# A change to a kernel

A Trainium2 kernel in Tile. Each change is traced through the code before it is run; then its result is given, and at the end why.

## The inputs

From the reference program:

~~~python
D_MODEL = 1024
BATCH = 1
SEQ = 512
DEPTH = 1
GRID_W = 64
CTX_LEN = 256
EPS = 1e-6
N_MOD = 6
HG_HEADS = 8
HG_DK = 128
HG_DV = 128
HG_WIDTH = HG_HEADS * HG_DK
HG_CHUNK = 32
CONV_WIDTH = D_MODEL
CONV_K = 3
N_HEADS = 16
N_KV_HEADS = 4
HEAD_DIM = 64
GQA_GROUP = N_HEADS // N_KV_HEADS
ATTN_WIDTH = N_HEADS * HEAD_DIM
KV_WIDTH = N_KV_HEADS * HEAD_DIM
Q_BLOCK = 128
ROPE_THETA = 10000.0
ATTN_SCALE = HEAD_DIM ** -0.5
N_BRANCHES = 3
IN_SPLITS = (HG_WIDTH,) * 5 + (CONV_WIDTH,) * 3 + (ATTN_WIDTH, KV_WIDTH, KV_WIDTH) + (D_MODEL,) * N_BRANCHES
IN_WIDTH = 5 * HG_WIDTH + 3 * CONV_WIDTH + ATTN_WIDTH + 2 * KV_WIDTH + N_BRANCHES * D_MODEL
N_EXPERTS = 16
EXPERT_FF = 1024
CAPACITY_FACTOR = 2
kernel_name = 'hybrid_diffusion_hgrn2_conv_gqa_ecmoe'
_drawn_inputs = setup_inputs
def setup_inputs(seed: int = 0) -> dict:
    key = jax.random.key(seed)
    ks = jax.random.split(key, 23)
    def nrm(k, shape, scale):
        return jax.random.normal(k, shape, jnp.float32) * scale
    return {
        'x': nrm(ks[0], (BATCH, SEQ, D_MODEL), 1.0),
        'c': nrm(ks[1], (BATCH, D_MODEL), 1.0),
        'ctx': nrm(ks[2], (BATCH, CTX_LEN, D_MODEL), 1.0),
        'c_ctx': nrm(ks[3], (D_MODEL,), 1.0),
        'ada_w': nrm(ks[4], (DEPTH, D_MODEL, N_MOD * D_MODEL), 0.5 * D_MODEL ** -0.5),
        'ada_b': nrm(ks[5], (DEPTH, N_MOD * D_MODEL), 0.02),
        'norm1_g': 1.0 + nrm(ks[6], (DEPTH, D_MODEL), 0.1),
        'norm2_g': 1.0 + nrm(ks[7], (DEPTH, D_MODEL), 0.1),
        'w_in': nrm(ks[8], (DEPTH, D_MODEL, IN_WIDTH), D_MODEL ** -0.5),
        'hg_lb_logits': nrm(ks[9], (DEPTH, 2, HG_WIDTH), 1.0),
        'hg_norm_g': 1.0 + nrm(ks[10], (DEPTH, HG_WIDTH), 0.1),
        'conv_w': nrm(ks[11], (DEPTH, CONV_K, CONV_WIDTH), CONV_K ** -0.5),
        'q_norm_g': 1.0 + nrm(ks[12], (DEPTH, HEAD_DIM), 0.1),
        'k_norm_g': 1.0 + nrm(ks[13], (DEPTH, HEAD_DIM), 0.1),
        'w_proj_a': nrm(ks[14], (DEPTH, HG_WIDTH, D_MODEL), HG_WIDTH ** -0.5),
        'w_proj_b': nrm(ks[15], (DEPTH, CONV_WIDTH, D_MODEL), CONV_WIDTH ** -0.5),
        'w_proj_c': nrm(ks[16], (DEPTH, ATTN_WIDTH, D_MODEL), ATTN_WIDTH ** -0.5),
        'w_out': nrm(ks[17], (DEPTH, D_MODEL, D_MODEL), D_MODEL ** -0.5),
        'router_w': nrm(ks[18], (DEPTH, D_MODEL, N_EXPERTS), D_MODEL ** -0.5),
        'w_gate': nrm(ks[19], (DEPTH, N_EXPERTS, D_MODEL, EXPERT_FF), D_MODEL ** -0.5),
        'w_up': nrm(ks[20], (DEPTH, N_EXPERTS, D_MODEL, EXPERT_FF), D_MODEL ** -0.5),
        'w_down': nrm(ks[21], (DEPTH, N_EXPERTS, EXPERT_FF, D_MODEL), EXPERT_FF ** -0.5),
        'final_norm_g': 1.0 + nrm(ks[22], (D_MODEL,), 0.1),
    }
def setup_inputs(seed=0):
    import zlib
    import numpy as np
    out = dict(_drawn_inputs(seed))
    spreads = {}
    factors = {'ctx': 7.296,
     'c_ctx': 3.165,
     'norm2_g': 3.078,
     'hg_norm_g': 4.908,
     'q_norm_g': 8.0,
     'k_norm_g': 8.0}
    for name, (base, spread) in spreads.items():
        noise = np.random.default_rng([zlib.crc32(name.encode()), seed]).standard_normal(out[name].shape)
        drawn = base * np.exp(spread * noise) if base else spread * noise
        out[name] = jnp.asarray(drawn.astype(out[name].dtype))
    for name, factor in factors.items():
        out[name] = (out[name] * factor).astype(out[name].dtype)
    return out
~~~

## The kernel

This version passes the check below. Parts that the changes do not touch are left out, as marked.

~~~python
from contextlib import ExitStack
import numpy as np
import concourse.bass as bass
import concourse.tile as tile
from concourse import mybir
F32 = mybir.dt.float32
F32R = mybir.dt.float32r
U8 = mybir.dt.uint8
AF = mybir.ActivationFunctionType
OP = mybir.AluOpType
AX = mybir.AxisListType
PSUM = bass.MemoryType.PSUM
D = 1024
S = 512
CT = 256
NT = CT + S
KC = D // 128
HEADS = 8
EPS = 1e-6
W_Q, W_ZF, W_ZB, W_I, W_G, W_P5, W_P6, W_P7 = (i * 1024 for i in range(8))
W_AQ = 8192
W_AK = 9216
W_AV = 9472
W_GATE = 9728
NE = 16
CAP = 64
RING = 17
RA = 7
RB = 15
class Stop(Exception):
    pass
def body(tc, x, ctx, cvec, ada_w, ada_b, n1g, n2g, hgn, convw, qg, kg, fng, w_in, w_pa, w_pb, w_pc, w_out,
         router, w_gate, w_up, w_down, ident_d, masks_d, cos_d, sin_d, iota_d, out, dbg=None, stop=None, es=None):
    nc = tc.nc
    act, dve, pool, pe, sp = nc.scalar, nc.vector, nc.gpsimd, nc.tensor, nc.sync
    dbg = dbg or {}
    def opn(name, side="left", space=None, bufs=1, **kw):
        e = ExitStack()
        if space is None:
            p = e.enter_context(tc.tile_pool(name=name, bufs=bufs, side=side, **kw))
        else:
            p = e.enter_context(tc.tile_pool(name=name, bufs=bufs, space=space, **kw))
        es.push(lambda *a, e=e: e.close())
        return p, e
    def dump(name, src):
        if name in dbg:
            sp.dma_start(dbg[name], src)
    const, const_e = opn("const")
    ident = const.tile([128, 128], F32, name="ident")
    identr = const.tile([128, 128], F32R, name="identr")
    eps = const.tile([128, 1], F32, name="eps")
    ones = const.tile([128, 128], F32, name="ones")
    gac = const.tile([128, KC], F32, name="gac")
    gfc = const.tile([128, KC], F32, name="gfc")
    masks = const.tile([128, 8, 128], U8, name="masks")
    iota = const.tile([128, 64], F32, name="iota")
    vecs = const.tile([128, 8, 8], F32, name="vecs")
    ab = const.tile([128, 2, 2, 8], F32, name="ab")
    ab2 = const.tile([128, 2, 8], F32, name="ab2")
    modT = const.tile([128, 4, 4, 2], F32, name="modT")
    rt = const.tile([128, KC, NE], F32, name="rt")
    ps, ps_e = opn("ps", space=PSUM, bufs=2)
    def split(hi, lo, src):
        act.activation(hi, src, AF.Copy)
        dve.tensor_sub(lo, src, hi)
    sp.dma_start(ident, ident_d)
    act.dma_start(vecs[:, 0], n1g)
    act.dma_start(vecs[:, 1], n2g)
# ... lines 69 to 71 left out
    dve.memset(ones, 1.0)
    dve.tensor_copy(identr, ident)
    ws, ws_e = opn("ws", bufs=2)
    oTp, oT_e = opn("oTp")
    oK = oTp.tile([128, 4, D], F32, name="oK")
    sso = oTp.tile([128, HEADS, 4], F32, name="sso")
    hlp, hl_e = opn("hlp")
    hH = hlp.tile([128, KC, S], F32R, name="hH")
    hL = hlp.tile([128, KC, S], F32R, name="hL")
    hcp, hc_e = opn("hcp")
    cH = hcp.tile([128, KC, CT], F32R, name="cH")
    cL = hcp.tile([128, KC, CT], F32R, name="cL")
    st, st_e = opn("st", side="right")
    cs = st.tile([128, KC, 2], F32, name="cs")
    sp.dma_start(cs, cvec)
    sc = const.tile([128, KC, 32], F32, name="sc")
    dve.memset(sc, 0.0)
    sg0 = st.tile([128, KC, 2], F32, name="sg0")
    act.activation(sg0, cs, AF.Sigmoid)
    dve.tensor_mul(sc[:, :, 0:2], cs, sg0)
    xin = st.tile([128, 6, D], F32, name="xin")
# ... lines 93 to 96 left out
    def ada_start(g, tmp, psum, tag):
        adab = tmp.tile([128, 512], F32, name="adab")
        dve.memset(adab, 0.0)
        for j in range(4):
            for r in range(2):
                act.dma_start(adab[32 * j + r:32 * j + r + 1], ada_b[:, g, j])
        return g, adab, psum.tile([128, 512], F32, name=tag)
    def ada_step(job, k, w):
        g, adab, p = job
        sp.dma_start(w, ada_w[k * 128:(k + 1) * 128, g * 2048:(g + 1) * 2048])
        for j in range(4):
            pe.matmul(p[32 * j:32 * j + 32], sc[:, k], w[:, j * 512:(j + 1) * 512],
                      start=k == 0, stop=k == KC - 1)
    def ada_end(job, tmp):
        g, adab, p = job
        m = tmp.tile([128, 512], F32, name=f"mod{g}")
        dve.tensor_add(m, p, adab)
        pt = ps.tile([128, 4, 128], F32, name="d")
        for c in range(4):
            pe.transpose(pt[:, c], m[:, c * 128:(c + 1) * 128], ident)
        dve.tensor_copy(modT, pt.rearrange("p c (j r) -> p c j r", r=32)[:, :, :, 0:2])
        return m
    def wraw():
        return ws.tile([128, 2048], F32, name="raw", bufs=3)
    ss = st.tile([128, 6], F32, name="ss")
    xnT = st.tile([128, KC, NT], F32, name="xnT")
    for t in range(6):
        junk = st.tile([128, D], F32, name="junk")
        act.activation(junk, xin[:, t], AF.Square, accum_out=ss[:, t:t + 1])
    act.activation(ss, ss, AF.Sqrt, scale=1.0 / D, bias=eps)
    dve.reciprocal(ss, ss)
    for t in range(6):
        dve.tensor_scalar(xin[:, t], xin[:, t], ss[:, t:t + 1], None, op0=OP.mult)
    pst, pst_e = opn("pst", space=PSUM, bufs=4)
    for k in range(KC):
        for t0, n in ((0, 2), (2, 4)):
            pt = pst.tile([128, 4, 128], F32, name="pt")
            for t in range(n):
                pe.transpose(pt[:, t], xin[:, t0 + t, k * 128:(k + 1) * 128], ident)
            dve.tensor_copy(xnT[:, k, t0 * 128:(t0 + n) * 128], pt[:, 0:n].rearrange("p t c -> p (t c)"))
    pst_e.close()
    mkf = st.tile([128, 8, 128], F32, name="mkf")
    turn = [0]
    def adaw():
        turn[0] ^= 1
        return st.tile([128, 2048], F32, name="adaw", bufs=2) if turn[0] else wraw()
    job = ada_start(0, st, ps, "d")
    for k in range(KC):
        ada_step(job, k, adaw())
    ada_end(job, st)
    for r in range(2):
# ... lines 148 to 150 left out
        a_v = ab[:, r, 0].rearrange("p (j c) -> p j c", j=2)
        dve.scalar_tensor_tensor(a_v, sc_v, 1.0, g_v, op0=OP.add, op1=OP.mult)
        dve.tensor_copy(ab[:, r, 1].rearrange("p (j c) -> p j c", j=2), sh_v)
    for k in range(KC):
        for hi, lo, o, n, r in ((cH, cL, 0, CT, 1), (hH, hL, CT, S, 0)):
            hf = st.tile([128, S], F32, name="hf", bufs=2)
            dve.tensor_scalar(hf[:, :n], xnT[:, k, o:o + n], ab[:, r, 0, k:k + 1], ab[:, r, 1, k:k + 1],
                              op0=OP.mult, op1=OP.add)
            split(hi[:, k], lo[:, k], hf[:, :n])
    first = [None]
    def small_loads():
        sp.dma_start(mkf, masks_d)
        sp.dma_start(iota, iota_d)
        sp.dma_start(rt, router)
        pool.tensor_copy(masks, mkf)
    last_w = [None]
    def wblock(src, c0):
        raw = ws.tile([128, KC, 256], F32, name="raw", bufs=3)
        last_w[0] = sp.dma_start(raw, src[:, c0:c0 + 256].rearrange("(k p) n -> p k n", p=128))
        wh = ws.tile([128, KC, 256], F32R, name="wh")
        wl = ws.tile([128, KC, 256], F32R, name="wl")
        split(wh, wl, raw)
        return wh, wl
    def mm3(p, lh, ll, rh, rl):
        for k in range(KC):
            pe.matmul(p, lh(k), rh(k), start=k == 0, stop=False)
            pe.matmul(p, lh(k), rl(k), start=False, stop=False)
            pe.matmul(p, ll(k), rh(k), start=False, stop=k == KC - 1)
    def cols(w, i):
        return (lambda k: w[0][:, k, i * 128:(i + 1) * 128]), (lambda k: w[1][:, k, i * 128:(i + 1) * 128])
    def lat_T(w, i, act_h=None, act_l=None):
        p = ps.tile([128, 512], F32, name="d")
        a, b = act_h if act_h is not None else hH, act_l if act_l is not None else hL
        mm3(p, *cols(w, i), lambda k: a[:, k], lambda k: b[:, k])
        return p
    def ctx_T(w, i):
        p = ps.tile([128, 512], F32, name="d")
        mm3(p[:, :CT], *cols(w, i), lambda k: cH[:, k], lambda k: cL[:, k])
        return p
    def tok(w, t, p):
        h, l, o = (cH, cL, t * 128) if t < 2 else (hH, hL, (t - 2) * 128)
        mm3(p, lambda k: h[:, k, o:o + 128], lambda k: l[:, k, o:o + 128],
            lambda k: w[0][:, k], lambda k: w[1][:, k])
    first[0] = wblock(w_in, W_I)
    small_loads()
    st_e.close()
    if stop == "A":
        dump("hH", hH.bitcast(F32)); dump("hL", hL.bitcast(F32)); dump("cH", cH.bitcast(F32))
        raise Stop
    bp, b_e = opn("bp", side="right", reuse_waits="tile")
    bT = bp.tile([128, KC, S], F32, name="bT")
    hg, hg_e = opn("hg", side="right", reuse_waits="tile")
    pc, pc_e = opn("pc", space=PSUM, bufs=3)
    def hgrn_head(h, v, tt, kk, qq, qs):
        A = hg.tile([128, 4, 128], F32, name="A", bufs=2)
        ksum = hg.tile([128, S + 2], F32, name="kc", bufs=2)[:, 0:S]
        pool.tensor_add(ksum, kk[:, 0, CT:], kk[:, 1, CT:])
        p = pc.tile([128, 4, 128], F32, name="lv")
        for c in range(4):
            s = slice(c * 128, (c + 1) * 128)
            pe.matmul(p[:, c], ksum[:, s], qs[:, s], start=True, stop=True)
        act.activation(A, p, AF.Copy)
        W = S
        qo = qq.offset
        for lv in range(7):
            m = 1 << lv
            def pairs(ap):
                return ap.rearrange("p (n two m) -> p n two m", two=2, m=m)
            kc = hg.tile([128, S + 2], F32, name="kc", bufs=2)[:, 0:S]
            act.activation(pairs(kc),
                           bass.AP(tensor=kk.tensor, offset=kk.offset + CT,
                                   ap=[list(kk.ap[0]), [2 * m, S // (2 * m)], [NT + m, 2], [1, m]]), AF.Copy)
            p = pc.tile([128, 4, 128], F32, name="lv")
            for c in range(4):
                q_mix = bass.AP(tensor=qq.tensor, offset=qo + c * 128,
                                ap=[list(qq.ap[0]), [2 * m, 64 // m], [W + m, 2], [1, m]])
                pe.matmul(p[:, c], kc[:, c * 128:(c + 1) * 128], q_mix, start=True, stop=True)
            dve.copy_predicated(A, masks[:, lv:lv + 1].to_broadcast([128, 4, 128]), p)
            tf, tb = pairs(tt[:, 0]), pairs(tt[:, 1])
            n2 = NT // (2 * m)
            nq = S // (2 * m)
            nx = CT // (2 * m)
            kf, kb = pairs(kk[:, 0]), pairs(kk[:, 1])
            qb, qf = pairs(qq[:, 0]), pairs(qq[:, 1])
            dve.tensor_mul(qf[:, :, 1], qf[:, :, 1], tf[:, nx:, 0, 0:1].to_broadcast([128, nq, m]))
            dve.tensor_mul(qb[:, :, 0], qb[:, :, 0], tb[:, nx:, 1, 0:1].to_broadcast([128, nq, m]))
            dve.tensor_mul(kf[:, :, 0], kf[:, :, 0], tf[:, :, 1, 0:1].to_broadcast([128, n2, m]))
            pool.tensor_mul(kb[:, :, 1], kb[:, :, 1], tb[:, :, 0, 0:1].to_broadcast([128, n2, m]))
            ta = tt.rearrange("p d (n two m) -> p (d n) two m", two=2, m=m)
            dve.tensor_mul(ta[:, :, 0, 0:1], ta[:, :, 0, 0:1], ta[:, :, 1, 0:1])
        order = [(0, 0), (0, 1), (0, 2), (0, 3), (0, 4), (1, 1), (1, 0), (1, 5), (1, 4), (1, 3)]
        state = {}
        cur = {0: None, 1: None}
        for i0 in (0, 5):
            for j0, n in ((0, 4), (4, 1)):
                seg = order[i0 + j0:i0 + j0 + n]
                pk = pc.tile([128, 4, 128], F32, name="mi")
                for i, (d, c) in enumerate(seg):
                    pe.transpose(pk[:, i], kk[:, d, c * 128:(c + 1) * 128], ident)
                kt = hg.tile([128, 4, 128], F32, name="kt", bufs=1)
                act.activation(kt[:, :n], pk[:, :n], AF.Copy)
                pv = pc.tile([128, 4, 128], F32, name="mi")
                for i, (d, c) in enumerate(seg):
                    pe.matmul(pv[:, i], kt[:, i], v[:, c], start=True, stop=True)
                for i, (d, c) in enumerate(seg):
                    sn = hg.tile([128, 128], F32, name=f"S{d}", bufs=5)
# ... lines 257 to 264 left out
        po = pc.tile([128, 4, 128], F32, name="mi")
# ... lines 266 to 271 left out
        for c in range(4):
            jk = hg.tile([128, 128], F32, name="jk")
            act.activation(jk, po[:, c], AF.Square, accum_out=sso[:, h, c:c + 1])
    for r in range(4):
        w = first[0] or wblock(w_in, W_I + r * 256)
        first[0] = None
        vs = [hg.tile([128, 6, 128], F32, name="v", bufs=3) for _ in range(2)]
        if r:
            for t in range(0, 6, 2):
                p = ps.tile([128, 2, 256], F32, name="d")
                tok(w, t, p[:, 0])
                tok(w, t + 1, p[:, 1])
                for i in range(2):
                    act.activation(vs[i][:, t:t + 2], p[:, :, i * 128:i * 128 + 128], AF.Copy)
        else:
            pt = [pc.tile([128, 512], F32, name="mi") for _ in range(3)] + \
                 [pc.tile([128, 512], F32, name="lv") for _ in range(3)]
            for k in range(KC):
                for t in range(6):
                    h_, l_, o = (cH, cL, t * 128) if t < 2 else (hH, hL, (t - 2) * 128)
                    hs, ls = h_[:, k, o:o + 128], l_[:, k, o:o + 128]
                    q = pt[t][:, :256]
                    pe.matmul(q, hs, w[0][:, k], start=k == 0, stop=False)
                    pe.matmul(q, hs, w[1][:, k], start=False, stop=False)
                    pe.matmul(q, ls, w[0][:, k], start=False, stop=k == KC - 1)
            for t in range(6):
                for i in range(2):
                    act.activation(vs[i][:, t], pt[t][:, i * 128:i * 128 + 128], AF.Copy)
        hd = []
        for i in range(2):
            tt = hg.tile([128, 2, NT], F32, name="tt", bufs=3)
            kk = hg.tile([128, 2, NT], F32, name="kk", bufs=3)
            qq = hg.tile([128, 2, S], F32, name="qq", bufs=3)
            hd.append((tt, kk, qq))
        for d, c0 in ((0, W_ZF), (1, W_ZB)):
            w = wblock(w_in, c0 + r * 256)
            for i in range(2):
                tt, kk, qq = hd[i]
                p = lat_T(w, i)
                act.activation(tt[:, d, CT:], p, AF.Sigmoid)
                act.activation(kk[:, d, CT:], p, AF.Sigmoid, scale=-1.0)
                p = ctx_T(w, i)
                act.activation(tt[:, d, :CT], p[:, :CT], AF.Sigmoid)
                act.activation(kk[:, d, :CT], p[:, :CT], AF.Sigmoid, scale=-1.0)
        w = wblock(w_in, W_Q + r * 256)
        for i in range(2):
            tt, kk, qq = hd[i]
            p = lat_T(w, i)
            qs = hg.tile([128, S], F32, name="qs", bufs=1)
            act.activation(qs, p, AF.Copy)
            dve.tensor_mul(qq[:, 1], qs, tt[:, 0, CT:])
            dve.tensor_mul(qq[:, 0], qs, tt[:, 1, CT:])
            hgrn_head(2 * r + i, vs[i], tt, kk, qq, qs)
    act.activation(sso, sso, AF.Sqrt, scale=1.0 / 128, bias=eps)
    dve.reciprocal(sso, sso)
    def conv(i, tmp, tag):
        w6 = wblock(w_in, W_P6 + i * 256)
        for c in range(2):
            p = lat_T(w6, c)
            act.activation(bT[:, 2 * i + c], p, AF.Copy)
        w7 = wblock(w_in, W_P7 + i * 256)
        for c in range(2):
            k = 2 * i + c
            p = lat_T(w7, c)
            u = tmp.tile([128, S + 2], F32, name=tag, bufs=2)
            pool.memset(u[:, 0:1], 0.0)
            pool.memset(u[:, S + 1:S + 2], 0.0)
            dve.tensor_mul(u[:, 1:S + 1], p, bT[:, k])
            dve.tensor_scalar(bT[:, k], u[:, 0:S], vecs[:, 3, k:k + 1], None, op0=OP.mult)
            for j in (1, 2):
                dve.scalar_tensor_tensor(bT[:, k], u[:, j:j + S], vecs[:, 3 + j, k:k + 1], bT[:, k],
                                         op0=OP.mult, op1=OP.add)
        w5 = wblock(w_in, W_P5 + i * 256)
        for c in range(2):
            p = lat_T(w5, c)
            dve.tensor_mul(bT[:, 2 * i + c], p, bT[:, 2 * i + c])
    conv(0, hg, "kc")
    conv(1, hg, "kc")
# ... lines 350 to 355 left out
    cT = cb.tile([128, KC, S], F32, name="cT")
    kv, kv_e = opn("kv", side="right", reuse_waits="tile")
    kn = kv.tile([128, 6, 4, 64], F32, name="kn")
    va = kv.tile([128, 6, 256], F32, name="va")
    ropeq = kv.tile([128, 4, 4, 32], F32, name="ropeq")
    ropek = kv.tile([128, 4, 4, 32], F32, name="ropek")
    gk = kv.tile([128, 64], F32, name="gk")
    kt_, kt_e = opn("ktmp", side="right", reuse_waits="tile")
    cst = kt_.tile([128, 2, 4, 32], F32, name="cst")
    gq = kt_.tile([128, 64], F32, name="gq")
    act.dma_start(cst[:, 0], cos_d)
    act.dma_start(cst[:, 1], sin_d)
    act.dma_start(gq, bass.AP(tensor=qg.tensor, offset=qg.offset, ap=[[0, 128], [1, 64]]))
    act.dma_start(gk, bass.AP(tensor=kg.tensor, offset=kg.offset, ap=[[0, 128], [1, 64]]))
    dve.tensor_scalar(gq, gq, 0.125, None, op0=OP.mult)
    for tab, g in ((ropeq, gq), (ropek, gk)):
        for i, (cs_i, par) in enumerate(((0, 0), (1, 1), (1, 0), (0, 1))):
            dve.tensor_mul(tab[:, i], cst[:, cs_i], g[:, None, par::2].to_broadcast([128, 4, 32]))
    w = wblock(w_in, W_AK)
    kf = kt_.tile([128, 6, 4, 64], F32, name="kf")
    ssk = kt_.tile([128, 6, 4], F32, name="ssk")
    for t in range(0, 6, 2):
        p = ps.tile([128, 2, 256], F32, name="d")
        tok(w, t, p[:, 0])
        tok(w, t + 1, p[:, 1])
        act.activation(kf[:, t:t + 2].rearrange("p t h d -> p t (h d)"), p, AF.Copy)
        sq = kt_.tile([128, 2, 4, 64], F32, name="sq", bufs=2)
        act.activation(sq.rearrange("p t h d -> p t (h d)"), p, AF.Square)
        dve.tensor_reduce(ssk[:, t:t + 2], sq, axis=AX.X, op=OP.add)
    act.activation(ssk, ssk, AF.Sqrt, scale=1.0 / 64, bias=eps)
    dve.reciprocal(ssk, ssk)
    def rope(out_v, in_v, tab, nt, tmp, nh=4):
        shape = [128, nt, nh, 32]
        x1, x2 = in_v[:, :, :, 0::2], in_v[:, :, :, 1::2]
        tb = [tab[:, i][:, :, None, :].to_broadcast(shape) for i in range(4)]
        ta = [tmp.tile(shape, F32, name=f"rope{i}") for i in range(4)]
        dve.tensor_mul(ta[0], x1, tb[0])
        pool.tensor_mul(ta[1], x2, tb[1])
        dve.tensor_sub(out_v[:, :, :, 0:32], ta[0], ta[1])
        dve.tensor_mul(ta[2], x1, tb[2])
        pool.tensor_mul(ta[3], x2, tb[3])
        dve.tensor_add(out_v[:, :, :, 32:64], ta[2], ta[3])
    dve.tensor_mul(kf, kf, ssk[:, :, :, None].to_broadcast([128, 6, 4, 64]))
    for par in range(2):
        dve.tensor_mul(kn[:, 0:2, :, par * 32:par * 32 + 32], kf[:, 0:2, :, par::2],
                       gk[:, None, None, par::2].to_broadcast([128, 2, 4, 32]))
    rope(kn[:, 2:6], kf[:, 2:6], ropek, 4, kt_)
    w = wblock(w_in, W_AV)
    for t in range(0, 6, 2):
        p = ps.tile([128, 2, 256], F32, name="d")
        tok(w, t, p[:, 0])
        tok(w, t + 1, p[:, 1])
        act.activation(va[:, t:t + 2], p, AF.Copy)
    kt_e.close()
    hc_e.close()
    at, at_e = opn("at", side="right", reuse_waits="tile")
    psc, psc_e = opn("psc", space=PSUM, bufs=2)
    for g in range(4):
        kst = at.tile([128, 2, NT], F32R, name="kst")
        for t0 in (0, 3):
            ksp = at.tile([128, 3, 2, 128], F32R, name="spl", bufs=2)
            src = kn[:, t0:t0 + 3, g, :]
            for r in range(2):
                act.activation(ksp[:, :, 0, r * 64:r * 64 + 64], src, AF.Copy)
                dve.tensor_sub(ksp[:, :, 1, r * 64:r * 64 + 64], src, ksp[:, :, 0, 0:64])
            for hl in range(2):
                p = psc.tile([128, 4, 128], F32R, name="tp")
                for t in range(3):
                    pe.transpose(p[:, t], ksp[:, t, hl], identr)
                act.activation(kst[:, hl, t0 * 128:(t0 + 3) * 128],
                               p[:, 0:3].rearrange("p t c -> p (t c)").bitcast(F32), AF.Copy)
        w = wblock(w_in, W_AQ + g * 256)
        qst = at.tile([128, 4, S], F32R, name="qst")
        for half in range(2):
            p = ps.tile([128, 2, 256], F32, name="d")
            tok(w, 2 + 2 * half, p[:, 0])
            tok(w, 3 + 2 * half, p[:, 1])
            qf = at.tile([128, 2, 4, 64], F32, name="qf")
            act.activation(qf.rearrange("p t h d -> p t (h d)"), p, AF.Copy)
            sq = at.tile([128, 2, 4, 64], F32, name="qsq")
            act.activation(sq.rearrange("p t h d -> p t (h d)"), p, AF.Square)
            ssq = at.tile([128, 2, 4], F32, name="ssq", bufs=2)
            dve.tensor_reduce(ssq, sq, axis=AX.X, op=OP.add)
            act.activation(ssq, ssq, AF.Sqrt, scale=1.0 / 64, bias=eps)
            dve.reciprocal(ssq, ssq)
            dve.tensor_mul(qf, qf, ssq[:, :, :, None].to_broadcast([128, 2, 4, 64]))
            qo = at.tile([128, 2, 4, 64], F32, name="qsq")
            rope(qo, qf, ropeq[:, :, 2 * half:2 * half + 2], 2, at)
            qsp = at.tile([128, 2, 4, 128], F32R, name="spl", bufs=2)
            split(qsp[:, :, :, 0:64], qsp[:, :, :, 64:128], qo)
            for hp in range(2):
                p = psc.tile([128, 4, 128], F32R, name="tp")
                for h2 in range(2):
                    for t in range(2):
                        pe.transpose(p[:, 2 * h2 + t], qsp[:, t, 2 * hp + h2], identr)
                act.activation(qst[:, 2 * hp:2 * hp + 2, half * 256:half * 256 + 256],
                               p.rearrange("p (h t) c -> p h (t c)", t=2).bitcast(F32), AF.Copy)
        for hp in range(2):
            den = at.tile([128, 4, 2], F32, name="den", bufs=2)
            for qt in range(4):
                pts = []
                for hh in range(2):
                    h = 2 * hp + hh
                    p = psc.tile([128, 2, 512], F32, name="sc")
                    ql = qst[:, h, qt * 128:qt * 128 + 128]
                    for b, n in ((0, 512), (1, 256)):
                        pe.matmul(p[:, b, :n], ql, kst[:, 0, b * 512:b * 512 + n], start=True, stop=False)
                        pe.matmul(p[:, b, :n], ql, kst[:, 1, b * 512:b * 512 + n], start=False, stop=True)
                    pf = p.rearrange("p a b -> p (a b)")[:, :NT]
                    mx = at.tile([128, 1], F32, name="mx", bufs=4)
                    dve.tensor_reduce(mx, pf, axis=AX.X, op=OP.max, negate=True)
                    e = at.tile([128, NT], F32, name="e", bufs=2)
                    act.activation(e, pf, AF.Exp, bias=mx, accum_out=den[:, qt, hh:hh + 1])
                    pt = at.tile([128, 6, 128], F32, name="pt", bufs=4)
                    for t0, n in ((0, 4), (4, 2)):
                        tp = psc.tile([128, 4, 128], F32, name="tp")
                        for t in range(n):
                            pe.transpose(tp[:, t], e[:, (t0 + t) * 128:(t0 + t + 1) * 128], ident)
                        if t0:
                            dve.tensor_copy(pt[:, t0:t0 + n], tp[:, :n])
                        else:
                            act.activation(pt[:, t0:t0 + n], tp[:, :n], AF.Copy)
                    pts.append(pt)
                av = psc.tile([128, 128], F32, name="tp")
                for t in range(6):
                    for hh in range(2):
                        pe.matmul(av[hh * 64:hh * 64 + 64], va[:, t, g * 64:g * 64 + 64], pts[hh][:, t],
                                  start=t == 0, stop=t == 5)
                dve.tensor_copy(cT[:, 2 * g + hp, qt * 128:qt * 128 + 128], av)
            dve.reciprocal(den, den)
            tp = psc.tile([128, 4, 128], F32, name="tp")
            for qt in range(4):
                rx = at.tile([128, 2, 64], F32, name="rx", bufs=2)
                dve.tensor_copy(rx, den[:, qt, :, None].to_broadcast([128, 2, 64]))
                pe.transpose(tp[:, qt], rx.rearrange("p a b -> p (a b)"), ident)
            dve.tensor_mul(cT[:, 2 * g + hp], cT[:, 2 * g + hp], tp.rearrange("p a b -> p (a b)"))
        if g in (1, 2):
            conv(g + 1, at, "u")
# ... lines 494 to 496 left out
    if stop == "C":
        dump("cT", cT)
        dump("bT", bT)
        raise Stop
# ... lines 501 to 504 left out
    def column(src, put):
        p = pl.tile([128, KC], F32, name="tp")
        for k in range(KC):
            pe.matmul(p[:, k:k + 1], src[:, k * 128:(k + 1) * 128], ones[:, 0:1], start=True, stop=True)
        put(p)
    def ada_more():
        if not todo:
            return
        g, k = todo.pop(0)
        w = wraw()
        sp.dma_start(w, ada_w[k * 128:(k + 1) * 128, g * 2048:(g + 1) * 2048])
        if k == 0:
            accs[g] = acp.tile([128, 2048], F32, name="acc")
            ab_r = acp.tile([1, 2048], F32, name="abr")
            act.dma_start(ab_r, ada_b[:, g].rearrange("o j n -> o (j n)"))
            dve.tensor_scalar(accs[g], w, sc[:, k, 0:1], None, op0=OP.mult)
            dve.tensor_add(accs[g][0:1], accs[g][0:1], ab_r)
        else:
            dve.scalar_tensor_tensor(accs[g], w, sc[:, k, 0:1], accs[g], op0=OP.mult, op1=OP.add)
        if k == KC - 1:
            lo, hi = accs[g][:, 0:1024], accs[g][:, 1024:2048]
            if g == 1:
                column(lo, lambda p: dve.tensor_copy(gac, p))
                column(hi, lambda p: dve.tensor_copy(ab2[:, 1], p))
            else:
                column(lo, lambda p: dve.scalar_tensor_tensor(ab2[:, 0], p, 1.0, vecs[:, 1], op0=OP.add,
                                                              op1=OP.mult))
                column(hi, lambda p: dve.tensor_copy(gfc, p))
    yp, y_e = opn("yp", reuse_waits="tile")
    y = yp.tile([128, KC, S], F32, name="y")
    brp, br_e = opn("brp", reuse_waits="tile", bufs=KC)
    sgp, sg_e = opn("sgp", reuse_waits="tile", bufs=2)
    def br_tiles(get):
        hs, ls = [], []
        for k in range(KC):
            h = brp.tile([128, S], F32R, name="brh")
            l = brp.tile([128, S], F32R, name="brl")
            split(h, l, get(k))
            hs.append(h)
            ls.append(l)
        return hs, ls
    def branch(b, w_p, get):
        hs = ls = None
        for j2 in range(4):
# ... lines 549 to 552 left out
            for i in range(2):
                p = lat_T(wg, i)
                sg = sgp.tile([128, S], F32, name="sg")
# ... lines 556 to 560 left out
            for i in range(2):
                j = 2 * j2 + i
                p = ps.tile([128, 512], F32, name="d")
# ... lines 564 to 575 left out
    x1 = xp.tile([128, 4, D], F32, name="x1")
    fn = xp.tile([128, D], F32, name="fn")
    act.dma_start(fn, bass.AP(tensor=fng.tensor, offset=fng.offset, ap=[[0, 128], [1, D]]))
    gsp, gs_e = opn("gsp", side="right", reuse_waits="tile")
    gs = gsp.tile([128, HEADS, S], F32, name="gs")
    for j2 in range(4):
        w = wblock(w_in, W_G + j2 * 256)
        for i in range(2):
            h = 2 * j2 + i
            p = lat_T(w, i)
            sg = sgp.tile([128, S], F32, name="sg")
            act.activation(sg, p, AF.Sigmoid)
            dve.tensor_mul(gs[:, h], sg, p)
    def a_lat(h):
        v = oK[:, :, h * 128:(h + 1) * 128]
        dve.tensor_mul(v, v, sso[:, h, :, None].to_broadcast([128, 4, 128]))
        p = pl.tile([128, 4, 128], F32, name="tp")
        for c in range(4):
            pe.transpose(p[:, c], v[:, c], ident)
        dve.scalar_tensor_tensor(gs[:, h], p.rearrange("p a b -> p (a b)"), vecs[:, 2, h:h + 1], gs[:, h],
                                 op0=OP.mult, op1=OP.mult)
        return gs[:, h]
# ... lines 598 to 600 left out
    gb_f = xp.tile([128, D], F32, name="gb_f")
    wo, wo_e = opn("wo", side="right", reuse_waits="tile")
    gb_a = wo.tile([128, D], F32, name="gb_a")
    for col, dst in ((gac, gb_a), (gfc, gb_f)):
        for h in range(2):
            p = ps.tile([128, 4, 128], F32, name="d")
            for c in range(4):
                dg = wo.tile([128, 128], F32, name="dg", bufs=2)
# ... lines 609 to 617 left out
    ssp = wo.tile([128, 4, 4], F32, name="ssp")
    ss2 = xp.tile([128, 4], F32, name="ss2")
    aff = xp.tile([128, 4, NE], F32, name="aff")
    ra = wo.tile([128, KC, NE], F32, name="ra")
    dve.tensor_mul(ra, rt, ab2[:, 0, :, None].to_broadcast([128, KC, NE]))
    rb = wo.tile([128, NE], F32, name="rb")
    pb = ps.tile([128, 512], F32, name="d")
# ... lines 625 to 628 left out
    lg = [pr_.tile([128, NE], F32, name=f"lg{t}") for t in range(4)]
    pend = []
    def partial_logits(j2, t):
        tp = pr_.tile([128, 2, 2, 128], F32, name="tp", bufs=2)
        for kk in range(2):
            for i in range(2):
                pe.transpose(tp[:, kk, i], x1[:, t + i, j2 * 256 + kk * 128:j2 * 256 + kk * 128 + 128], ident)
        xT = wo.tile([128, 2, 2, 128], F32, name="xT", bufs=3)
        act.activation(xT, tp, AF.Copy)
        for i in range(2):
            for kk in range(2):
                k = 2 * j2 + kk
                pe.matmul(lg[t + i], xT[:, kk, i], ra[:, k], start=k == 0, stop=k == KC - 1)
    for j2 in range(4):
        w = wblock(w_out, j2 * 256)
        cs_ = slice(j2 * 256, j2 * 256 + 256)
        xr = wo.tile([128, 4, 256], F32, name="xr", bufs=2)
        act.dma_start(xr, x[:, cs_].rearrange("(t p) n -> p t n", p=128))
        for t in range(0, 4, 2):
            p = ps.tile([128, 2, 256], F32, name="d")
# ... lines 649 to 652 left out
            xt = wo.tile([128, 2, 256], F32, name="xt", bufs=2)
# ... lines 654 to 658 left out
            for i in range(2):
                jk = wo.tile([128, 256], F32, name="jk", bufs=2)
                act.activation(jk, x1[:, t + i, cs_], AF.Square, accum_out=ssp[:, t + i, j2:j2 + 1])
    partial_logits(*pend.pop())
    dve.tensor_reduce(ss2, ssp, axis=AX.X, op=OP.add)
# ... lines 664 to 687 left out
    def more(n):
        for mat, e, kk in wsrc[len(loaded):len(loaded) + n]:
            t = rings[len(loaded) % RING].tile([128, 2, D], F32, name="mw")
            sp.dma_start(t, mat[e, kk * 256:kk * 256 + 256].rearrange("(a p) f -> p a f", p=128))
            loaded.append(t)
# ... lines 693 to 695 left out
    wsel = sm.tile([128, NE // 2], F32, name="wsel")
    slot = sm.tile([128, 4, NE], F32, name="slot")
    rp, rp_e = opn("rp", side="right", reuse_waits="tile")
    mx = rp.tile([128, 4], F32, name="rmx")
    dve.tensor_reduce(mx, aff, axis=AX.X, op=OP.max)
    dve.tensor_sub(aff, aff, mx[:, :, None].to_broadcast([128, 4, NE]))
    act.activation(aff, aff, AF.Exp)
    dve.tensor_reduce(mx, aff, axis=AX.X, op=OP.add)
    dve.reciprocal(mx, mx)
    dve.tensor_mul(aff, aff, mx[:, :, None].to_broadcast([128, 4, NE]))
    pa = ps.tile([128, S], F32, name="d")
    for t in range(4):
        pe.transpose(pa[:NE, t * 128:(t + 1) * 128], aff[:, t], ident)
    wk = rp.tile([NE, S], F32, name="wk")
    dve.tensor_copy(wk, pa[:NE])
    for r in range(CAP // 8):
        m8 = rp.tile([NE, 8], F32, name="m8", bufs=2)
        dve.max(m8, wk)
        dve.match_replace(wk, m8, wk, -1.0)
    msk = rp.tile([NE, S], F32, name="msk")
    dve.tensor_scalar(msk, wk, 0.0, None, op0=OP.is_lt)
    one16 = rp.tile([NE, S], F32, name="one16")
    pool.memset(one16, 1.0)
    pos = rp.tile([NE, S], F32, name="pos")
    dve.tensor_tensor_scan(pos, one16, msk, 0.0, OP.mult, OP.add)
    dve.tensor_mul(pos, pos, msk)
    pp_ = ps.tile([128, 4, NE], F32, name="d")
# ... lines 723 to 734 left out
    acc = mo.tile([128, 4, D], F32, name="moe")
    def gather(pr):
        e0 = 2 * pr
        oh = mo.tile([128, 4, 2, CAP], F32R, name="oh", bufs=2)
# ... lines 739 to 741 left out
        ohs = mo.tile([128, 4, 2 * CAP], F32, name="ohs", bufs=2)
        dve.tensor_mul(ohs, ohf, ss2[:, :, None].to_broadcast([128, 4, 2 * CAP]))
        xT = mo.tile([128, KC, 2 * CAP], F32, name="xT", bufs=2)
        for k4 in range(2):
            p = ps.tile([128, 4, 128], F32, name="d")
# ... lines 747 to 752 left out
        pw = ps.tile([128, NE], F32, name="d")
# ... lines 754 to 761 left out
    def nxt():
        t = loaded[used[0]]
        used[0] += 1
        return t
    for pr in range(NE // 2):
        xT, oh = xs[pr]
        pg = pm.tile([128, 2, 512], F32, name="pg")
        pu = pm.tile([128, 2, 512], F32, name="pu")
        py = pm.tile([128, 2, 512], F32, name="py")
# ... lines 771 to 782 left out
        hid = mo.tile([128, D], F32, name="hid")
        act.activation(hid, pg.rearrange("p a b -> p (a b)"), AF.Silu)
        dve.tensor_mul(hid, hid, pu.rearrange("p a b -> p (a b)"))
        hT = mo.tile([128, KC, 128], F32, name="hT")
        for h4 in range(2):
            tp = ps.tile([128, 4, 128], F32, name="d")
# ... lines 789 to 801 left out
        oT_t = mo.tile([128, S], F32R, name="ohT")
        tp = ps.tile([128, 4, 128], F32R, name="d")
# ... lines 804 to 806 left out
        yt = mo.tile([128, D], F32, name="hid")
        yH = mo.tile([128, D], F32R, name="yH")
        yL = mo.tile([128, D], F32R, name="yL")
# ... lines 810 to 816 left out
        for t in range(4):
            for hf_ in range(2):
                sl = slice(hf_ * 512, hf_ * 512 + 512)
                p = ps.tile([128, 512], F32, name="d")
# ... lines 821 to 827 left out
    for t in range(4):
        jk = mo.tile([128, D], F32, name="hid")
        sf = mo.tile([128, 1], F32, name="sf", bufs=4)
# ... lines 831 to 835 left out
def layout(inp):
    f = {k: np.ascontiguousarray(np.asarray(v)) for k, v in inp.items()}
    def pp(v):
        return v.reshape(8, 128).T
# ... lines 840 to 872 left out
    a["iota_d"] = np.tile(np.arange(1, 65, dtype=np.float32), (128, 1))
    return {k: np.ascontiguousarray(v) for k, v in a.items()}
_ORDER = ["x", "ctx", "cvec", "ada_w", "ada_b", "n1g", "n2g", "hgn", "convw", "qg", "kg", "fng", "w_in", "w_pa",
          "w_pb", "w_pc", "w_out", "router", "w_gate", "w_up", "w_down", "ident_d", "masks_d", "cos_d", "sin_d",
          "iota_d"]
def kernel(**inputs):
# ... lines 879 to 883 left out
    for n in _ORDER:
        arrays[f"in_{n}_dram"] = lay[n]
        args[n] = nc.dram_tensor(f"in_{n}_dram", lay[n].shape, mybir.dt.from_np(lay[n].dtype),
                                 kind="ExternalInput").ap()
    args["out"] = nc.dram_tensor("out_0_dram", (1, S, D), F32, kind="ExternalOutput").ap()
# ... lines 889 to 894 left out
~~~

## The check

Each version is built for the chip and then run in the instruction-level simulator with its race detector on. The run must end, and the outputs must be finite and agree with the reference within bounds. A version can fail by a data race, a semaphore race, a deadlock, NaN or inf, wrong values, a read of memory that it has not written, or a refusal by the build. The simulator fills memory that was never written with NaN and refuses most reads of bytes that still belong to an earlier tile. Tile gives a tile its slot at its first write; tiles of one tag take their slots in the order in which the code first writes them, while other ready work may be reordered; a deadlock over slots is found when the kernel is built.

## Change 1, to the kernel above

~~~diff
--- before.py
+++ after.py
@@ -27,6 +27,7 @@
 RING = 17
 RA = 7
 RB = 15
+MANUAL = {mybir.EngineType.PE}
 class Stop(Exception):
     pass
 def body(tc, x, ctx, cvec, ada_w, ada_b, n1g, n2g, hgn, convw, qg, kg, fng, w_in, w_pa, w_pb, w_pc, w_out,
@@ -171,11 +172,15 @@
         wl = ws.tile([128, KC, 256], F32R, name="wl")
         split(wh, wl, raw)
         return wh, wl
-    def mm3(p, lh, ll, rh, rl):
+    def mm3_steps(p, lh, ll, rh, rl):
         for k in range(KC):
             pe.matmul(p, lh(k), rh(k), start=k == 0, stop=False)
             pe.matmul(p, lh(k), rl(k), start=False, stop=False)
             pe.matmul(p, ll(k), rh(k), start=False, stop=k == KC - 1)
+            yield
+    def mm3(*a):
+        for _ in mm3_steps(*a):
+            pass
     def cols(w, i):
         return (lambda k: w[0][:, k, i * 128:(i + 1) * 128]), (lambda k: w[1][:, k, i * 128:(i + 1) * 128])
     def lat_T(w, i, act_h=None, act_l=None):
@@ -183,13 +188,21 @@
         a, b = act_h if act_h is not None else hH, act_l if act_l is not None else hL
         mm3(p, *cols(w, i), lambda k: a[:, k], lambda k: b[:, k])
         return p
+    def lat_T_steps(w, i):
+        p = ps.tile([128, 512], F32, name="d")
+        for _ in mm3_steps(p, *cols(w, i), lambda k: hH[:, k], lambda k: hL[:, k]):
+            yield 2
+        return p
     def ctx_T(w, i):
         p = ps.tile([128, 512], F32, name="d")
         mm3(p[:, :CT], *cols(w, i), lambda k: cH[:, k], lambda k: cL[:, k])
         return p
     def tok(w, t, p):
+        for _ in tok_steps(w, t, p):
+            pass
+    def tok_steps(w, t, p):
         h, l, o = (cH, cL, t * 128) if t < 2 else (hH, hL, (t - 2) * 128)
-        mm3(p, lambda k: h[:, k, o:o + 128], lambda k: l[:, k, o:o + 128],
+        return mm3_steps(p, lambda k: h[:, k, o:o + 128], lambda k: l[:, k, o:o + 128],
             lambda k: w[0][:, k], lambda k: w[1][:, k])
     first[0] = wblock(w_in, W_I)
     small_loads()
@@ -324,16 +337,15 @@
             hgrn_head(2 * r + i, vs[i], tt, kk, qq, qs)
     act.activation(sso, sso, AF.Sqrt, scale=1.0 / 128, bias=eps)
     dve.reciprocal(sso, sso)
-    def conv(i, tmp, tag):
-        w6 = wblock(w_in, W_P6 + i * 256)
+    def conv6(i, w):
         for c in range(2):
-            p = lat_T(w6, c)
+            p = yield from lat_T_steps(w, c)
             act.activation(bT[:, 2 * i + c], p, AF.Copy)
-        w7 = wblock(w_in, W_P7 + i * 256)
+    def conv7(i, w, tmp, tag, bufs):
         for c in range(2):
             k = 2 * i + c
-            p = lat_T(w7, c)
-            u = tmp.tile([128, S + 2], F32, name=tag, bufs=2)
+            p = yield from lat_T_steps(w, c)
+            u = tmp.tile([128, S + 2], F32, name=tag, bufs=bufs)
             pool.memset(u[:, 0:1], 0.0)
             pool.memset(u[:, S + 1:S + 2], 0.0)
             dve.tensor_mul(u[:, 1:S + 1], p, bT[:, k])
@@ -341,12 +353,31 @@
             for j in (1, 2):
                 dve.scalar_tensor_tensor(bT[:, k], u[:, j:j + S], vecs[:, 3 + j, k:k + 1], bT[:, k],
                                          op0=OP.mult, op1=OP.add)
-        w5 = wblock(w_in, W_P5 + i * 256)
+    def conv5(i, w):
         for c in range(2):
-            p = lat_T(w5, c)
+            p = yield from lat_T_steps(w, c)
             dve.tensor_mul(bT[:, 2 * i + c], p, bT[:, 2 * i + c])
-    conv(0, hg, "kc")
-    conv(1, hg, "kc")
+    def conv_items(i, tmp, tag, bufs):
+        return [(W_P6 + i * 256, lambda w: conv6(i, w)), (W_P7 + i * 256, lambda w: conv7(i, w, tmp, tag, bufs)),
+                (W_P5 + i * 256, lambda w: conv5(i, w))]
+    class Filler:
+        def __init__(self, items):
+            self.items, self.cur, self.credit = list(items), None, 0.0
+            self.w = wblock(w_in, self.items[0][0])
+        def fill(self, amount):
+            self.credit += amount
+            while self.credit > 0 and (self.cur or self.items):
+                if self.cur is None:
+                    w, fn = self.w, self.items.pop(0)[1]
+                    self.cur = fn(w)
+                    self.w = wblock(w_in, self.items[0][0]) if self.items else None
+                try:
+                    self.credit -= next(self.cur)
+                except StopIteration:
+                    self.cur = None
+        def drain(self):
+            self.fill(1e9)
+    Filler(conv_items(0, hg, "kc", 2) + conv_items(1, hg, "kc", 2)).drain()
     hg_e.close()
     pc_e.close()
     if stop == "B":
@@ -358,11 +389,11 @@
     kn = kv.tile([128, 6, 4, 64], F32, name="kn")
     va = kv.tile([128, 6, 256], F32, name="va")
     ropeq = kv.tile([128, 4, 4, 32], F32, name="ropeq")
-    ropek = kv.tile([128, 4, 4, 32], F32, name="ropek")
-    gk = kv.tile([128, 64], F32, name="gk")
     kt_, kt_e = opn("ktmp", side="right", reuse_waits="tile")
     cst = kt_.tile([128, 2, 4, 32], F32, name="cst")
     gq = kt_.tile([128, 64], F32, name="gq")
+    gk = kt_.tile([128, 64], F32, name="gk")
+    ropek = kt_.tile([128, 4, 4, 32], F32, name="ropek")
     act.dma_start(cst[:, 0], cos_d)
     act.dma_start(cst[:, 1], sin_d)
     act.dma_start(gq, bass.AP(tensor=qg.tensor, offset=qg.offset, ap=[[0, 128], [1, 64]]))
@@ -410,8 +441,9 @@
     hc_e.close()
     at, at_e = opn("at", side="right", reuse_waits="tile")
     psc, psc_e = opn("psc", space=PSUM, bufs=2)
-    for g in range(4):
-        kst = at.tile([128, 2, NT], F32R, name="kst")
+    ksts, qsts, dens = {}, {}, {}
+    def keys(g):
+        kst = at.tile([128, 2, NT], F32R, name="kst", bufs=2)
         for t0 in (0, 3):
             ksp = at.tile([128, 3, 2, 128], F32R, name="spl", bufs=2)
             src = kn[:, t0:t0 + 3, g, :]
@@ -424,12 +456,16 @@
                     pe.transpose(p[:, t], ksp[:, t, hl], identr)
                 act.activation(kst[:, hl, t0 * 128:(t0 + 3) * 128],
                                p[:, 0:3].rearrange("p t c -> p (t c)").bitcast(F32), AF.Copy)
-        w = wblock(w_in, W_AQ + g * 256)
-        qst = at.tile([128, 4, S], F32R, name="qst")
+                yield 0.4
+        ksts[g] = kst
+    def queries(g, w):
+        yield from keys(g)
+        qst = at.tile([128, 4, S], F32R, name="qst", bufs=2)
         for half in range(2):
             p = ps.tile([128, 2, 256], F32, name="d")
-            tok(w, 2 + 2 * half, p[:, 0])
-            tok(w, 3 + 2 * half, p[:, 1])
+            for i in range(2):
+                for _ in tok_steps(w, 2 + 2 * half + i, p[:, i]):
+                    yield 1
             qf = at.tile([128, 2, 4, 64], F32, name="qf")
             act.activation(qf.rearrange("p t h d -> p t (h d)"), p, AF.Copy)
             sq = at.tile([128, 2, 4, 64], F32, name="qsq")
@@ -443,6 +479,10 @@
             rope(qo, qf, ropeq[:, :, 2 * half:2 * half + 2], 2, at)
             qsp = at.tile([128, 2, 4, 128], F32R, name="spl", bufs=2)
             split(qsp[:, :, :, 0:64], qsp[:, :, :, 64:128], qo)
+            pend = qsp
+            if half == 0:
+                first_half = qsp
+        for half, qsp in ((0, first_half), (1, pend)):
             for hp in range(2):
                 p = psc.tile([128, 4, 128], F32R, name="tp")
                 for h2 in range(2):
@@ -450,47 +490,74 @@
                         pe.transpose(p[:, 2 * h2 + t], qsp[:, t, 2 * hp + h2], identr)
                 act.activation(qst[:, 2 * hp:2 * hp + 2, half * 256:half * 256 + 256],
                                p.rearrange("p (h t) c -> p h (t c)", t=2).bitcast(F32), AF.Copy)
-        for hp in range(2):
-            den = at.tile([128, 4, 2], F32, name="den", bufs=2)
-            for qt in range(4):
-                pts = []
-                for hh in range(2):
-                    h = 2 * hp + hh
-                    p = psc.tile([128, 2, 512], F32, name="sc")
-                    ql = qst[:, h, qt * 128:qt * 128 + 128]
-                    for b, n in ((0, 512), (1, 256)):
-                        pe.matmul(p[:, b, :n], ql, kst[:, 0, b * 512:b * 512 + n], start=True, stop=False)
-                        pe.matmul(p[:, b, :n], ql, kst[:, 1, b * 512:b * 512 + n], start=False, stop=True)
-                    pf = p.rearrange("p a b -> p (a b)")[:, :NT]
-                    mx = at.tile([128, 1], F32, name="mx", bufs=4)
-                    dve.tensor_reduce(mx, pf, axis=AX.X, op=OP.max, negate=True)
-                    e = at.tile([128, NT], F32, name="e", bufs=2)
-                    act.activation(e, pf, AF.Exp, bias=mx, accum_out=den[:, qt, hh:hh + 1])
-                    pt = at.tile([128, 6, 128], F32, name="pt", bufs=4)
-                    for t0, n in ((0, 4), (4, 2)):
-                        tp = psc.tile([128, 4, 128], F32, name="tp")
-                        for t in range(n):
-                            pe.transpose(tp[:, t], e[:, (t0 + t) * 128:(t0 + t + 1) * 128], ident)
-                        if t0:
-                            dve.tensor_copy(pt[:, t0:t0 + n], tp[:, :n])
-                        else:
-                            act.activation(pt[:, t0:t0 + n], tp[:, :n], AF.Copy)
-                    pts.append(pt)
-                av = psc.tile([128, 128], F32, name="tp")
-                for t in range(6):
-                    for hh in range(2):
-                        pe.matmul(av[hh * 64:hh * 64 + 64], va[:, t, g * 64:g * 64 + 64], pts[hh][:, t],
-                                  start=t == 0, stop=t == 5)
-                dve.tensor_copy(cT[:, 2 * g + hp, qt * 128:qt * 128 + 128], av)
+                yield 0.7
+        qsts[g] = qst
+    units = [(g, hp, qt, hh) for g in range(4) for hp in range(2) for qt in range(4) for hh in range(2)]
+    ev, pv = {}, {}
+    def scores(u):
+        g, hp, qt, hh = units[u]
+        if qt == 0 and hh == 0:
+            dens[g, hp] = at.tile([128, 4, 2], F32, name="den", bufs=2)
+        p = psc.tile([128, 2, 512], F32, name="sc")
+        ql = qsts[g][:, 2 * hp + hh, qt * 128:qt * 128 + 128]
+        for b, n in ((0, 512), (1, 256)):
+            pe.matmul(p[:, b, :n], ql, ksts[g][:, 0, b * 512:b * 512 + n], start=True, stop=False)
+            pe.matmul(p[:, b, :n], ql, ksts[g][:, 1, b * 512:b * 512 + n], start=False, stop=True)
+        pf = p.rearrange("p a b -> p (a b)")[:, :NT]
+        mx = at.tile([128, 1], F32, name="mx", bufs=4)
+        dve.tensor_reduce(mx, pf, axis=AX.X, op=OP.max, negate=True)
+        e = at.tile([128, NT], F32, name="e", bufs=2)
+        act.activation(e, pf, AF.Exp, bias=mx, accum_out=dens[g, hp][:, qt, hh:hh + 1])
+        ev[u] = e
+    def turn_probs(u):
+        e = ev.pop(u)
+        pt = at.tile([128, 6, 128], F32, name="pt", bufs=4)
+        for t0, n in ((0, 4), (4, 2)):
+            tp = psc.tile([128, 4, 128], F32, name="tp")
+            for t in range(n):
+                pe.transpose(tp[:, t], e[:, (t0 + t) * 128:(t0 + t + 1) * 128], ident)
+            if t0:
+                dve.tensor_copy(pt[:, t0:t0 + n], tp[:, :n])
+            else:
+                act.activation(pt[:, t0:t0 + n], tp[:, :n], AF.Copy)
+        pv[u] = pt
+    def values(u):
+        g, hp, qt, _ = units[u]
+        pts = [pv.pop(u - 1), pv.pop(u)]
+        av = psc.tile([128, 128], F32, name="tp")
+        for t in range(6):
+            for hh in range(2):
+                pe.matmul(av[hh * 64:hh * 64 + 64], va[:, t, g * 64:g * 64 + 64], pts[hh][:, t],
+                          start=t == 0, stop=t == 5)
+        dve.tensor_copy(cT[:, 2 * g + hp, qt * 128:qt * 128 + 128], av)
+        if qt == 3:
+            den = dens[g, hp]
             dve.reciprocal(den, den)
             tp = psc.tile([128, 4, 128], F32, name="tp")
-            for qt in range(4):
+            for q in range(4):
                 rx = at.tile([128, 2, 64], F32, name="rx", bufs=2)
-                dve.tensor_copy(rx, den[:, qt, :, None].to_broadcast([128, 2, 64]))
-                pe.transpose(tp[:, qt], rx.rearrange("p a b -> p (a b)"), ident)
+                dve.tensor_copy(rx, den[:, q, :, None].to_broadcast([128, 2, 64]))
+                pe.transpose(tp[:, q], rx.rearrange("p a b -> p (a b)"), ident)
             dve.tensor_mul(cT[:, 2 * g + hp], cT[:, 2 * g + hp], tp.rearrange("p a b -> p (a b)"))
-        if g in (1, 2):
-            conv(g + 1, at, "u")
+    def q_item(g):
+        return W_AQ + g * 256, lambda w: queries(g, w)
+    c2, c3 = conv_items(2, at, "u", 1), conv_items(3, at, "u", 1)
+    Filler([q_item(0)]).drain()
+    fl = Filler([c2[0], q_item(1), c2[1], q_item(2), c2[2], q_item(3)] + c3)
+    with tc.manual_schedule(engines=MANUAL):
+        scores(0)
+        scores(1)
+        for u in range(len(units)):
+            fl.fill(2.2)
+            turn_probs(u)
+            if u + 2 < len(units):
+                scores(u + 2)
+            if u % 2 == 0 and u:
+                fl.fill(1.2)
+                values(u - 1)
+            fl.fill(2.2)
+        values(len(units) - 1)
+        fl.drain()
     at_e.close()
     kv_e.close()
     psc_e.close()
~~~

### Trace

1. The hunks in order.
 - `MANUAL` names the PE engine.
 - `mm3` becomes the generator `mm3_steps`, one yield per k. `lat_T_steps` and `tok_steps` are built on it, with tag "d" in `ps`.
 - `conv` is split into `conv6`, `conv7` and `conv5`. `Filler` prefetches the next block through `wblock` (tags "raw", "wh", "wl").
 - `ropek` and `gk` move from `kv` to `kt_`.
 - `kst` and `qst` get two slots, and "u" in `at` gets one.
 - `queries` holds both `qsp` tiles (tag "spl") before transposing.
 - Attention becomes `scores`, `turn_probs` and `values` over 64 units, with PE under `manual_schedule`.

2. Do the generators do the same arithmetic? `mm3` exhausts `mm3_steps`, and `tok` exhausts `tok_steps`. `lat_T_steps` yields 2 eight times and then returns `p`, which `yield from` hands to `conv6`. The evacuation follows on the next `next`. `start=k == 0` and `stop=k == KC - 1` are unchanged, so each chain still has 24 matmuls.

3. A "d" accumulation is now left open while other matmuls run. Can a foreign `start` clear its bits? The Trainium skill's PSUM page says a starting matmul clears bits of its own 2 KiB bank only. Interleaved work writes "sc" and "tp", which are other banks: 2 ("d") + 4 ("sc", two banks each) + 2 ("tp") = 8. One generator is current at a time, so no second group opens in that bank. Inside `queries`, `p[:, 1]` starts after `p[:, 0]` has finished; data survives a bit clear, so both halves stand.

4. Does `qsts[g]` exist when `scores` asks for it?
 - Costs: a conv item is 2·8·2 = 32. A query item is 4·0.4 + 32 + 4·0.7 = 36.4.
 - Group 1 needs 32 + 36.4 = 68.4 with positive credit left. Its first score, unit 16, is called at u = 14.
 - Credit after u = 13 is 14·4.4 + 6·1.2 = 68.8, and 71.0 after the first fill at u = 14. The generator therefore resumes past its last yield and runs `qsts[g] = qst`.
 - Group 2 needs 136.8; at u = 30 the credit is 132 + 16.8 + 2.2 = 151.
 - Group 3 needs 205.2; at u = 46 it is 202.4 + 26.4 + 2.2 = 231.
 The tightest margin is 2.6, and it holds; no lookup misses.

5. With PE fixed in code order, does any slot wait on later PE work?
 - "kst": `keys(2)` starts after 100.4 credits, near u = 20. The last group-0 score, unit 15, is issued at u = 13. `keys(3)` starts after 168.8, near u = 33 or 34; unit 31 is issued at u = 29.
 - "qst" is first written later in the same generators, so its release is earlier still.
 - "e": units 0 and 1 fill two slots. `turn_probs(0)` reads e0 before `scores(2)` writes e2, and so to unit 63.
 - "pt": at u = 2 tiles 0, 1 and 2 are live, then `values(1)` frees two. At most three of four are held.
 - "den": group-half 2 starts at u = 14, after `values(7)` at u = 8 ended half 0.
 - "sc": unit u + 2 needs the max and exp of unit u, neither of which waits on later PE work.

6. "spl" has two slots and both `qsp` tiles are held together. The order per group is ksp, ksp, qsp0, qsp1. Both ksp are transposed inside `keys` before any query matmul, so their slots return. The next ksp belongs to the next query item, after all four transposing passes. In `for half, qsp in ((0, first_half), (1, pend))` the pairing of half and tile is right.

7. "wh" and "wl" have two slots. `fill` pops an item and calls `wblock` for the following one when the preceding generator has ended: c2[0] runs with q1 held; when q1 starts, c2[0] is over and c2[1] takes its slot. At the last item `self.w` is None. Two are live at most. No cycle appears.

8. "u" with one slot: the c = 1 memset waits for the three DVE reads of c = 0. Those need no later PE work. `conv7` runs after `conv6` has written the same `bT` columns, and `conv5` after that; `fl.drain()` ends all of them before the pools close.

9. "tp" carries transposes and `av`. Every writer is PE, each allocation is followed at once by its writes, and readers are ACT or DVE copies. For the last `tp` in `values`, two `rx` slots rotate: the third copy waits for the first transpose, already earlier on PE.

10. The moved `ropek` and `gk`: both are written by the DMA and table loop, and read by `kn[:, 0:2]` and `rope(kn[:, 2:6], ...)` before `kt_e.close()`. `keys` reads only `kn`, and `queries` reads `ropeq`, which stays in `kv`. No read outlives the pool.

11. Space during `at`, bytes per partition with 32-byte padding.
 - const 5024, ws 57344, oTp 16512, hlp 32768, bT 16384, cT 16384, kv 14336: 158752.
 - at: kst 12288, spl 8192, qst 16384, qf and qsq 4096, ssq 64, rope 4096, den 64, mx 128, e 6144, pt 12288, rx 1024, u 2080: 66848.
 - Total 225600.
 This exceeds the 208 KiB (212992) that the skill's SBUF page calls usable after the descriptor scratch. The passing `hg` phase already prints 128032 + 16384 + 76352 = 220768, so that carveout cannot be charged here. The page's 224 KiB active size is 229376, leaving 3776. An intermediate limit is not excluded, but without the `u` and `kv` savings the sum would be 229984, just over that size, which fits a layout trimmed to this limit.

12. Units and tail: `values` runs for 1, 3, ..., 61 in the loop and 63 after it. Each gets `pv` of its pair; `qt == 3` normalises the full `cT` column after its four copies. Operands and engines are as before: Pool touches only SBUF, PE writes only PSUM.

13. Forecast: no fault is found. The riskiest new access is the unit-16 read of `qsts[1]`, closed by credit 71.0 against 68.4 and `qsts[g] = qst`. The remaining doubts are the SBUF total and how the builder treats the manual PE order; passing is expected.

Verdict before the run: it passes the check (chance of passing: 83 in 100).

### Result

The version passed the check.

## Why change 1 passed

A near version deadlocked:

~~~text
DeadlockException: Deadlock detected!
Tile kst_5961 (needed by I-5971, InstActivation from kernel.py::457) is waiting for a slot of tag 'kst' (without tag= or offset=, a tile's tag is its name) of pool 'at' (bufs=2); all of that tag's slots are held by kst_4631, kst_5275.
Tile wh_6375 (needed by I-6377, InstActivation from kernel.py::65) is waiting for a slot of tag 'wh' (without tag= or offset=, a tile's tag is its name) of pool 'ws' (bufs=2); all of that tag's slots are held by wh_5689, wh_5957.
[cut]
~~~

From that version to this one:

~~~diff
--- before.py
+++ after.py
@@ -544,5 +544,5 @@
     c2, c3 = conv_items(2, at, "u", 1), conv_items(3, at, "u", 1)
     Filler([q_item(0)]).drain()
-    fl = Filler([q_item(1), c2[0], q_item(2), c2[1], q_item(3), c2[2]] + c3)
+    fl = Filler([c2[0], q_item(1), c2[1], q_item(2), c2[2], q_item(3)] + c3)
     with tc.manual_schedule(engines=MANUAL):
         scores(0)
~~~

The easiest place to break is `kst` with `bufs=2` while `MANUAL` keeps PE in code order. `keys(3)` needs the slot of group 1, which is freed only after `scores(31)`, issued at u = 29.

`fl = Filler([c2[0], q_item(1), c2[1], q_item(2), c2[2], q_item(3)] + c3)` puts 168.8 credits (three conv items of 32, two query items of 36.4) before `keys(3)`. The credit reaches 168.8 only after u = 33, so all group 1 scores already stand ahead on PE.

The near version lists each query item before its conv item, so only 136.8 credits precede `keys(3)`. After u = 27 the credit is 28·4.4 + 13·1.2 = 138.8, and `keys(3)` starts there, ahead of `scores(30)` and `scores(31)`. Its ACT copy into `kst` waits for group 1. Its later transposes need a "tp" slot which that copy must free, so PE stops before those scores.

The message agrees: `kst_5961`, likely group 3, waits while `kst_4631` and `kst_5275`, likely groups 1 and 2, hold both slots. The `wh_6375` line is likely a consequence of the same stall. The rule comes from the code's order and counts and from the message.

On a chip. No chip run of this version is shown, and a pass in the simulator leaves that open.

The trace in hindsight. Step 5 decided it: 168.8 credits for `keys(3)`, near u = 33 or 34, against unit 31 at u = 29. That is the real risk, correctly counted, though step 13 names the `qsts[1]` lookup as the riskiest instead.

Three steps have false words.
- Step 4: "71.0 after the first fill at u = 14. The generator therefore resumes". It resumes one fill earlier, at the end of u = 13, since 68.8 exceeds 68.4. The lookup holds either way.
- Step 5: "its release is earlier still" for `qst`. The same `scores` matmuls read `qst` and `kst`, so the release is the same; only the first write is later.
- Step 9: "readers are ACT or DVE copies". The last `tp` in `values` is read by `dve.tensor_mul(cT[:, 2 * g + hp], cT[:, 2 * g + hp], tp.rearrange("p a b -> p (a b)"))`, which is no copy. It needs no later PE work, so the conclusion stands.

The SBUF sum of 225600 bytes recounts. The pass settles the two doubts left open in step 13: the space total and the builder's handling of the manual PE order.

To carry over. When work that fills a rotating tag is interleaved by credit into a fixed PE order, count for each refill whether the last PE reader of the slot it reuses is already issued; reordering the filler's list moves that point.
